# A change to a kernel

A Trainium2 kernel in Tile for eight cores. Each change is traced through the code before it is run; then its result is given, and at the end why.

## The inputs

From the reference program:

~~~python
D_MODEL = 1024
BATCH = 1
SEQ = 2048
DEPTH = 1
CTX_LEN = 256
GRID_W = 64
D_INNER = 2 * D_MODEL
W_POOL = D_INNER // 2
W_SSD = D_INNER - W_POOL
POOL_WINDOWS = (2, 4, 8, 16)
N_POOL_GROUPS = len(POOL_WINDOWS)
POOL_GROUP_W = W_POOL // N_POOL_GROUPS
SSD_HEADDIM = 64
SSD_HEADS = W_SSD // SSD_HEADDIM
SSD_GROUPS = 4
SSD_HEADS_PER_GROUP = SSD_HEADS // SSD_GROUPS
D_STATE = 128
D_CONV = 4
CONV_LEFT = D_CONV // 2
CHUNK = 128
N_DIR = 2
GN = SSD_GROUPS * D_STATE
CONV_DIM = W_SSD + 2 * GN
OFF_POOL_Z = W_POOL
OFF_SSD_Z = 2 * W_POOL
OFF_XBC = 2 * W_POOL + W_SSD
OFF_DT = OFF_XBC + CONV_DIM
PROJ_DIM = OFF_DT + N_DIR * SSD_HEADS
EPS = 1e-6
kernel_name = "hybrid_pool_ssd_prefix_dit_block"
_first_inputs = setup_float32
_narrow_inputs = setup_float32
~~~

The reference program's inputs, by name, type and shape, before any split over the cores:

~~~text
x: bfloat16 [1, 2048, 1024]
c: bfloat16 [1, 1024]
ctx: bfloat16 [1, 256, 1024]
c_ctx: bfloat16 [1024]
norm_w: bfloat16 [1, 1024]
w_ada: bfloat16 [1, 1024, 3072]
b_ada: bfloat16 [1, 3072]
w_in: bfloat16 [1, 1024, 5152]
conv_w: bfloat16 [1, 4, 2048]
conv_b: bfloat16 [1, 2048]
a_log: bfloat16 [1, 2, 16]
dt_bias: bfloat16 [1, 2, 16]
d_skip: bfloat16 [1, 16]
ssd_norm_w: bfloat16 [1, 1024]
pool_w: bfloat16 [1, 4, 256, 256]
pool_scale: bfloat16 [1, 1024]
w_out: bfloat16 [1, 2048, 1024]
final_norm_w: bfloat16 [1024]
~~~

## The kernel

This version passes the check below. Parts that the changes do not touch are left out, as marked.

~~~python
import ml_dtypes
import numpy as np
from concourse import bass, mybir
from concourse.libnrt import PhysicalAddress, get_dma_mask_from_physical, logical_to_physical_core_id
BF = mybir.dt.bfloat16
F32 = mybir.dt.float32
AF = mybir.ActivationFunctionType
OP = mybir.AluOpType
G8 = [list(range(8))]
ALL = ("core_a", "core_b", "hbm")
GRP = ("core_a", "core_b")
EPS = 1e-6
def input_shard_spec():
    return {
        "ctx": (None, ALL, None),
        "w_ada": (None, None, ALL),
        "b_ada": (None, ALL),
        "a_log": (None, None, GRP),
        "dt_bias": (None, None, GRP),
        "d_skip": (None, GRP),
        "pool_w": (None, GRP, None, "hbm"),
        "pool_scale": (None, ALL),
    }
def _tables():
    i = np.arange(128)
    ident = np.eye(128)
    uf = (i[:, None] <= i[None, :]).astype(np.float32)
    ub = (i[:, None] >= i[None, :]).astype(np.float32)
    cb = np.concatenate([ident, uf, ub], 1).astype(ml_dtypes.bfloat16)
    cf = np.concatenate([ident, uf, ub], 1).astype(np.float32)
    def box(n, w):
        m = np.zeros((n, n))
        for t in range(n):
            lo, hi = max(t - w // 2, 0), min(t + w - w // 2, n)
            m[lo:hi, t] = 1.0 / (hi - lo)
        return m
# ... lines 37 to 47 left out
def kernel(tc, ins, outs):
    nc = tc.nc
    out = outs[0]
    V, S, P, T = nc.vector, nc.scalar, nc.gpsimd, nc.tensor
    cb_np, cf_np, pool_np, hm_np = _tables()
    cb_d = nc.inline_tensor(cb_np, name="cb_table")
    cf_d = nc.inline_tensor(cf_np, name="cf_table")
    pool_d = nc.inline_tensor(pool_np, name="pool_table")
    half_d = nc.inline_tensor(hm_np, name="half_table")
    pid = nc.partition_id()
# ... lines 58 to 63 left out
    with contextlib.ExitStack() as es:
        big = es.enter_context(tc.tile_pool(name="big", bufs=1))
        sb = es.enter_context(tc.tile_pool(name="sb", bufs=1))
        dr = es.enter_context(tc.tile_pool(name="dr", bufs=1, space=bass.MemoryType.DRAM))
        ps = es.enter_context(tc.tile_pool(name="ps", bufs=1, space=bass.MemoryType.PSUM))
        def mm_ps(name="mm"):
            return ps.tile([128, 512], F32, name=name, tag="mm", bufs=4)
        def tr_ps(name="tr", dt=BF, n=1024):
            return ps.tile([128, n], dt, name=name, tag="tr", bufs=2)
        def sm_ps(name="sm"):
            return ps.tile([128, 512], F32, name=name, tag="sm", bufs=2)
        xc = big.tile([32, 1024], BF, name="xc", offset=130144)
        nc.sync.dma_start(out=xc[:], in_=ins["ctx"][0])
        rows1 = big.tile([27, 128], BF, name="rows1", offset=147552)
        S.dma_start(out=rows1[0:8, :], in_=ins["c"][0].rearrange("(k p) -> k p", p=128))
        S.dma_start(out=rows1[8:16, :], in_=ins["c_ctx"][:].rearrange("(k p) -> k p", p=128))
        S.dma_start(out=rows1[16:24, :], in_=ins["norm_w"][0].rearrange("(k p) -> k p", p=128))
        S.dma_start(out=rows1[24:27, :], in_=ins["b_ada"][0].rearrange("(k p) -> k p", p=128))
        cb = sb.tile([128, 384], BF, name="cb")
        nc.sync.dma_start(out=cb[:], in_=cb_d[:])
        xi = [big.tile([128, 1024], BF, name=f"xi{q}", offset=52800 + 2048 * q) for q in range(2)]
        for q in range(2):
            nc.sync.dma_start(out=xi[q][:], in_=x_in[0, bass.ds(pid * 128 + q * 1024, 128), :])
        wada = big.tile([128, 8, 384], BF, name="wada", offset=124000)
        nc.sync.dma_start(out=wada[:], in_=ins["w_ada"][0].rearrange("(k p) c -> p k c", p=128))
        warm = sb.tile([1, 8], F32, name="warm")
        V.memset(warm[:], 0.0)
        S.activation(warm[:], warm[:], AF.Silu)
        ident = cb[:, 0:128]
        cf = big.tile([128, 384], F32, name="cf", offset=144480)
        wu = big.tile([128, 8, 256], BF, name="wu", offset=115808)
        wraw = big.tile([128, 8, 904], BF, name="wraw", offset=66560)
        dtb_in = sb.tile([1, 8], BF, name="dtb_in")
        nc.sync.dma_start(out=dtb_in[:], in_=ins["dt_bias"][:].rearrange("a d h -> a (d h)"))
        al_in = sb.tile([128, 8], BF, name="al_in")
        nc.sync.dma_start(out=al_in[:], in_=ins["a_log"][:].rearrange("a d h -> (a d h)").partition_broadcast(128))
        dsk_in = sb.tile([128, 4], BF, name="dsk_in")
        nc.sync.dma_start(out=dsk_in[:], in_=ins["d_skip"][0].partition_broadcast(128))
        hmask = sb.tile([128, 2], F32, name="hmask")
        nc.sync.dma_start(out=hmask[:], in_=half_d[bass.ds(half * 128, 128), :])
        nc.sync.dma_start(out=cf[:], in_=cf_d[:])
        w_k = w_in[0].rearrange("(k p) c -> p k c", p=128)
        wdt32 = big.tile([128, 8, 32], BF, name="wdt32", offset=147040)
# ... lines 107 to 110 left out
        rows2 = big.tile([21, 128], BF, name="rows2", offset=147808)
# ... lines 112 to 116 left out
        P.dma_start(out=rows2[8:12, :], in_=cw[:, bass.ds(g * 128 + 1024, 128)])
        P.dma_start(out=rows2[12:16, :], in_=cw[:, bass.ds(g * 128 + 1536, 128)])
# ... lines 119 to 127 left out
        P.dma_start(out=rows2[20:21, :], in_=ins["pool_scale"][:])
        nwr = sb.tile([128, 256], BF, name="nwr")
        P.dma_start(
            out=nwr[:], in_=ins["ssd_norm_w"][0, bass.ds(g * 256, 256)].partition_broadcast(128)
        )
        cbr = sb.tile([128, 256], BF, name="cbr")
        V.memset(cbr[:], 0.0)
        P.dma_start(out=cbr[0:1, :], in_=cbias[bass.ds(g * 256, 256)].rearrange("(j p) -> j p", j=1))
        nc.sync.dma_start(out=wraw[:, :, 648:776], in_=w_k[:, :, bass.ds(g * 128 + 4608, 128)])
        wlin = big.tile([128, 2, 128], BF, name="wlin", offset=146528)
        ptab = sb.tile([128, 384], BF, name="ptab")
        ones_f = big.tile([128, 128], F32, name="ones_f", offset=146016)
        P.memset(ones_f[:], 1.0)
        ones_b = sb.tile([128, 128], BF, name="ones_b")
        P.memset(ones_b[:], 1.0)
        t1 = tr_ps("t1")
        T.transpose(t1[:, 0:27], rows1[:], ident[0:27, 0:27])
        cols1 = sb.tile([128, 27], F32, name="cols1")
        V.tensor_copy(cols1[:], t1[:, 0:27])
        silc = sb.tile([128, 2, 8], BF, name="silc")
# ... lines 148 to 158 left out
        modo = sb.tile([128, 3, 2], F32, name="modo")
# ... lines 160 to 165 left out
        hms = big.tile([128, 9, 8, 132], BF, name="hms", offset=148576)
        hcT = big.tile([128, 8, 32], BF, name="hcT", offset=65088)
        junk = [big.tile([128, 1024], BF, name=f"junk{q}", offset=o) for q, o in ((0, 63040), (1, 140384))]
        xn = [big.tile([128, 1024], BF, name=f"xn{q}", offset=56896 + 2048 * q) for q in range(3)]
        ss = [sb.tile([128, 1], F32, name=f"ss{q}") for q in range(3)]
        rs = [sb.tile([128, 1], F32, name=f"rs{q}") for q in range(3)]
        def rsqrt(dst, x, n=2):
            np_, w = x.shape[0], x.shape[1]
            uid[0] += 1
            hx = sb.tile([128, w], F32, name=f"rq_h{uid[0]}", tag=f"rq_h{w}", bufs=2)
            y = sb.tile([128, w], F32, name=f"rq_y{uid[0]}", tag=f"rq_y{w}", bufs=2)
            t = sb.tile([128, w], F32, name=f"rq_t{uid[0]}", tag=f"rq_t{w}", bufs=2)
# ... lines 178 to 181 left out
            for i in range(n):
# ... lines 183 to 187 left out
                V.scalar_tensor_tensor(dst if i == n - 1 else y, t, 1.5, y, OP.add, OP.mult)
        def norm_rows(src, dst, np_, j):
            if j == 0:
                V.scalar_tensor_tensor(
                    junk[1][0:np_, :], src, 1.0 / 1024.0, src, OP.mult, OP.mult, accum_out=ss[j][0:np_, :]
                )
            else:
                S.activation(junk[0][0:np_, :], src, AF.Square, scale=1.0 / 32.0, accum_out=ss[j][0:np_, :])
            V.tensor_scalar(ss[j][0:np_, :], ss[j][0:np_, :], EPS, None, OP.add)
            rsqrt(rs[j][0:np_, :], ss[j][0:np_, :])
            V.tensor_scalar(dst, src, rs[j][0:np_, :], None, OP.mult)
# ... lines 199 to 224 left out
        modv = sb.tile([128, 24, 2], F32, name="modv")
        hmA = big.tile([128, 8, 8, 132], BF, name="hmA", offset=0)
        hmB = big.tile([128, 8, 8, 132], BF, name="hmB", offset=16896)
        hmc = big.tile([128, 8, 8, 32], BF, name="hmc", offset=132192)
        with tc.collective(
            replica_groups=G8, shared_outs=[modv[:], hmA[:], hmc[:]], sems=3, stream="in"
        ) as cc:
# ... lines 232 to 248 left out
            )
            cc.wait_inc(cc.sems[0], i0, acquire=[modv[:]])
            cc.wait_inc(cc.sems[1], i1, acquire=[hmc[:]])
            cc.wait_inc(cc.sems[2], i2, acquire=[hmA[:]])
        sh_b = sb.tile([128, 8, 2], BF, name="sh_b")
        V.tensor_copy(sh_b[:], modv[:, 0:8, :])
        A = sb.tile([128, 2, 8], F32, name="A")
        for c_ in range(2):
            V.scalar_tensor_tensor(A[:, c_, :], modv[:, 8:16, c_], 1.0, cols1[:, 16:24], OP.add, OP.mult)
        V.tensor_copy(
            wraw[:, :, 0:8].rearrange("p k (d h) -> p k d h", d=2),
            wdt32[:].rearrange("p k (d h) -> p k d h", d=2)[:, :, :, bass.ds(g * 4, 4)],
        )
        wctx = big.tile([128, 8, 384], BF, name="wctx", offset=81024)
        wdtc = big.tile([128, 8, 8], BF, name="wdtc", offset=148064)
        wlat = big.tile([128, 8, 904], BF, name="wlat", offset=101344)
        V.tensor_tensor(
            wdtc[:], wraw[:, :, 0:8], A[:, 1, :].unsqueeze(2).broadcast_to([128, 8, 8]), OP.mult
        )
        for k in range(8):
            S.activation(wctx[:, k, :], wraw[:, k, 264:648], AF.Copy, scale=A[:, 1, k : k + 1])
        S.dma_start(out=wu[:], in_=w_k[:, :, bass.ds(g * 256, 256)])
        S.dma_start(out=wlin[:], in_=ins["pool_w"][0, 0].rearrange("(k p) c -> p k c", p=128))
        S.dma_start(out=wraw[:, :, 776:904], in_=w_k[:, :, bass.ds(pid * 128 + 1024, 128)])
        S.dma_start(out=ptab[:], in_=pool_d[bass.ds(g * 128, 128), :])
        wo = big.tile([128, 16, 1024], BF, name="wo", offset=33792)
        wo_d = ins["w_out"][0].rearrange("(k p) c -> p k c", p=128)
        for j in range(8):
            S.dma_start(out=wo[:, j * 2 : j * 2 + 2, :], in_=wo_d[:, j * 2 : j * 2 + 2, :])
        hmn = big.tile([128, 8, 256], BF, name="hmn", offset=136288)
        V.tensor_copy(hmn[:].rearrange("p k (r t) -> p r k t", r=8), hmc[:])
        for k in range(8):
            V.tensor_scalar(wlat[:, k, 0:264], wraw[:, k, 0:264], A[:, 0, k : k + 1], None, OP.mult)
        for k in range(8):
            V.tensor_scalar(wlat[:, k, 264:776], wraw[:, k, 264:776], A[:, 0, k : k + 1], None, OP.mult)
        bcol_ps = sm_ps("bcol_ps")
        ccols = [264, 392, 520, 648, 776]
        for j, c0 in enumerate(ccols):
            for k in range(8):
                T.matmul(
                    bcol_ps[:, j * 2 : j * 2 + 2],
                    wraw[:, k, c0 : c0 + 128],
                    sh_b[:, k, :],
                    start=(k == 0),
                    stop=(k == 7),
                )
        bcol = sb.tile([128, 5, 2], F32, name="bcol")
        V.tensor_copy(bcol[:], bcol_ps[:, 0:10])
        brow_ps = sm_ps("brow_ps")
        for c0, n, c_, o0 in ((0, 8, 0, 0), (0, 8, 1, 8), (8, 256, 0, 16)):
            for k in range(8):
                T.matmul(
                    brow_ps[0:1, o0 : o0 + n],
                    sh_b[:, k, c_ : c_ + 1],
                    wraw[:, k, c0 : c0 + n],
                    start=(k == 0),
                    stop=(k == 7),
                )
        brow_zs = sb.tile([128, 264], BF, name="brow_zs")
        V.memset(brow_zs[:], 0.0)
        V.tensor_copy(brow_zs[0:1, 8:264], brow_ps[0:1, 16:272])
        dtrow = sb.tile([1, 2, 8], F32, name="dtrow")
        V.tensor_tensor(
            dtrow[:],
            brow_ps[0:1, 0:16].rearrange("p (c m) -> p c m", c=2),
            dtb_in[:].unsqueeze(1).broadcast_to([1, 2, 8]),
            OP.add,
        )
        dtb_ps = sm_ps("dtb_ps")
        T.matmul(dtb_ps[:, 0:16], ones_f[0:1, :], dtrow[:].rearrange("p c m -> p (c m)"), start=True, stop=True)
        dtb = sb.tile([128, 2, 8], F32, name="dtb")
        V.tensor_copy(dtb[:], dtb_ps[:, 0:16])
        hal = sb.tile([128, 8, 4], BF, name="hal")
        P.tensor_copy(hal[:, :, 0:2], hmA[:, 7, :, 128:130])
        P.tensor_copy(hal[:, :, 2:3], hmA[:, 0, :, 130:131])
        t2 = tr_ps("t2")
        T.transpose(t2[:, 0:21], rows2[:], ident[0:21, 0:21])
        cols2 = sb.tile([128, 21], F32, name="cols2")
        V.tensor_copy(cols2[:], t2[:, 0:21])
        diag = big.tile([128, 16, 128], BF, name="diag", offset=97248)
        dcol = [[k * 2 for k in range(4)], [k * 2 + 1 for k in range(4)], [8, 9, 10, 11], [12, 13, 14, 15]]
        for ti in range(4):
            for k in range(4):
                j = dcol[ti][k]
                V.tensor_scalar(diag[:, ti * 4 + k, :], ident, cols2[:, j : j + 1], None, OP.mult)
        cbcol = [cols2[:, 16 + ti : 17 + ti] for ti in range(4)]
        diagd = sb.tile([128, 4, 128], BF, name="diagd")
        dsk = sb.tile([128, 4], F32, name="dsk")
        V.tensor_copy(dsk[:], dsk_in[:])
        for h in range(4):
            V.tensor_scalar(diagd[:, h, :], ident, dsk[:, h : h + 1], None, OP.mult)
        a8 = sb.tile([128, 8], F32, name="a8")
        grow = sb.tile([128, 1024], BF, name="grow")
        for kk in range(2):
            gp = mm_ps("gp")
            for k in range(4):
                dg = big.tile([128, 128], BF, name=f"dg{kk}{k}", offset=142432 + 256 * (k % 2))
                V.tensor_scalar(dg[:], ident, modv[:, 16 + kk * 4 + k, 0:1], None, OP.mult)
                T.matmul(gp[:, k * 128 : k * 128 + 128], ones_b[:], dg[:], start=True, stop=True)
            S.copy(grow[:, kk * 512 : kk * 512 + 512], gp[:])
        uT = [big.tile([128, 1027], BF, name=f"uT{t}", offset=87296 + 2080 * t) for t in range(4)]
        uTc = [big.tile([128, 259], BF, name=f"uTc{t}", offset=95616 + 544 * t) for t in range(3)]
        for t in range(3):
            P.memset(uTc[t][:, 0:2], 0.0)
            P.memset(uTc[t][:, 258:259], 0.0)
            pc = mm_ps("pc")
            for k in range(8):
                T.matmul(
                    pc[:, 0:256],
                    wctx[:, k, t * 128 : t * 128 + 128],
                    hmn[:, k, :],
                    start=(k == 0),
                    stop=(k == 7),
                )
            V.tensor_scalar(uTc[t][:, 2:258], pc[:, 0:256], bcol[:, t, 1:2], None, OP.add)
        dtv = sb.tile([128, 10, 8], F32, name="dtv")
        zs = sb.tile([128, 8, 256], BF, name="zs")
        for i in range(10):
            pz = mm_ps("pz")
            for k in range(8):
                if i < 2:
                    T.matmul(
                        pz[:, 0:8], hmn[:, k, i * 128 : i * 128 + 128], wdtc[:, k, :], start=(k == 0), stop=(k == 7)
                    )
                else:
                    T.matmul(
                        pz[:, 0:264], hmA[:, i - 2, k, 0:128], wlat[:, k, 0:264], start=(k == 0), stop=False
                    )
            if i >= 2:
                T.matmul(pz[:, 0:264], ones_b[:], brow_zs[:], start=False, stop=True)
            V.tensor_tensor(dtv[:, i, :], pz[:, 0:8], dtb[:, 1 if i < 2 else 0, :], OP.add)
            if i >= 2:
                S.activation(zs[:, i - 2, :], pz[:, 8:264], AF.Silu)
        dta = sb.tile([128, 10, 8], F32, name="dta")
        e_ = sb.tile([128, 10, 8], F32, name="e_")
        lg = sb.tile([128, 10, 8], F32, name="lg")
        po = sb.tile([128, 10, 8], F32, name="po")
        mk = sb.tile([128, 10, 8], mybir.dt.uint32, name="mk")
        dt = sb.tile([128, 10, 8], F32, name="dt")
        adt = sb.tile([128, 10, 8], F32, name="adt")
# ... lines 389 to 406 left out
        ac = sb.tile([128, 20, 8], F32, name="ac")
        V.tensor_copy(ac[:], ac_ps[:, 0:160])
        tot = ac[:, 10:20, :]
        dcy = sb.tile([128, 10, 8], F32, name="dcy")
        S.activation(dcy[:], tot, AF.Exp)
        tmp = sb.tile([128, 10, 8], F32, name="tmp")
        wst = sb.tile([128, 10, 8], F32, name="wst")
# ... lines 414 to 417 left out
        tots = sb.tile([128, 8, 8], F32, name="tots")
        V.tensor_copy(tots[:, :, 0:4], tot[:, 9:1:-1, 0:4])
        V.tensor_copy(tots[:, :, 4:8], tot[:, 2:10, 4:8])
        aft = sb.tile([128, 9, 8], F32, name="aft")
# ... lines 422 to 425 left out
        wend = sb.tile([128, 8, 8], F32, name="wend")
        V.tensor_tensor(wend[:, :, 0:4], aft[:, 7::-1, 0:4], wst[:, 2:10, 0:4], OP.mult)
        V.tensor_tensor(wend[:, :, 4:8], aft[:, 0:8, 4:8], wst[:, 2:10, 4:8], OP.mult)
        lnd = sb.tile([128, 8, 8], F32, name="lnd")
        acl = sb.tile([128, 8, 8], F32, name="acl")
        V.tensor_scalar(lnd[:], dt[:, 2:10, :], 1e-38, None, OP.max)
        S.activation(lnd[:], lnd[:], AF.Ln)
        V.tensor_tensor(acl[:], ac[:, 2:10, :], lnd[:], OP.subtract)
        acT_ps = ps.tile([128, 512], F32, name="acT_ps", tag="sm", bufs=2)
        T.transpose(acT_ps[0:64, 0:128], ac[:, 2:10, :].rearrange("p c m -> p (c m)"), cf[:, 0:128])
        acT = sb.tile([64, 128], F32, name="acT")
        V.tensor_copy(acT[:], acT_ps[0:64, 0:128])
        eaT = big.tile([64, 128], BF, name="eaT", offset=148192)
        S.activation(eaT[:], acT[:], AF.Exp)
        ea_d = dr.tile([64, 128], BF, name="ea_d")
        nc.sync.dma_start(out=ea_d[:], in_=eaT[:])
        ac_d = dr.tile([64, 128], F32, name="ac_d")
        nc.sync.dma_start(out=ac_d[:], in_=acT[:])
        for j in range(16):
            V.tensor_tensor(wo[:, j, :], wo[:, j, :], grow[:], OP.mult)
        P.tensor_copy(hms[:, 8, 0, 131:132], wo[:, 15, 0:1])
        with tc.collective(replica_groups=G8, shared_outs=[hmB[:]], sems=1, stream="in2") as cc:
            i3 = cc.remote_dma_broadcast_einops(
                hmB[:].rearrange("p r k t -> p r (k t)"),
# ... lines 450 to 490 left out
        SC = [big.tile([128, 2, 8, 128], BF, name=f"SC{i}", offset=sc_o[i]) for i in range(8)]
        ar_o = [132192, 136288, 140384, 144480, 148576, 87296, 91392, 132192]
        segs = {}
        def decay(i):
            AR = big.tile([128, 8, 128], F32, name=f"AR{i}", offset=ar_o[i])
            nc.sync.dma_start(
                out=AR[:].rearrange("p m l -> p (m l)"),
                in_=ac_d[i * 8 : i * 8 + 8, :].rearrange("m l -> (m l)").partition_broadcast(128),
            )
            nc.sync.dma_start(
                out=SC[i][:, 1].rearrange("p m l -> p (m l)"),
                in_=ea_d[i * 8 : i * 8 + 8, :].rearrange("m l -> (m l)").partition_broadcast(128),
            )
            for m in range(8):
                V.tensor_scalar(
                    AR[:, m, :], AR[:, m, :], acl[:, i, m : m + 1], lnd[:, i, m : m + 1], OP.subtract, OP.min
                )
            segs[i] = AR
        def decay_exp(i):
            S.activation(SC[i][:, 0], segs[i][:], AF.Exp, bias=zc[:])
        for i in range(5):
            decay(i)
        BT = sb.tile([128, 10, 128], BF, name="BT")
        CT = sb.tile([128, 8, 128], BF, name="CT")
        xt = sb.tile([128, 10, 256], BF, name="xt")
        Bt = sb.tile([128, 10, 128], BF, name="Bt")
        def conv_ch(t, src, o, n, dst):
            pv = mm_ps("pv")
            for k in range(4):
                T.matmul(pv[:, 0:n], diag[:, t * 4 + k, :], src[:, o + k : o + k + n], start=(k == 0), stop=(k == 3))
            S.activation(dst, pv[:, 0:n], AF.Silu, bias=cbcol[t])
        def conv_tok(src, o, i):
            pv = mm_ps("pvt")
            for t in range(2):
# ... lines 525 to 548 left out
        for j in range(2):
# ... lines 550 to 552 left out
            V.tensor_copy(Bt[:, j * 5 : j * 5 + 5, :], tb[:, 0:640])
        def weigh(eng, dst, i, w):
            eng.tensor_tensor(
                dst.rearrange("p (d h c) -> p d h c", d=2, h=4),
                xt[:, i, :].rearrange("p (h c) -> p h c", h=4).unsqueeze(1).broadcast_to([128, 2, 4, 64]),
                w.rearrange("p (d h) -> p d h", d=2).unsqueeze(3).broadcast_to([128, 2, 4, 64]),
                OP.mult,
            )
        xw = [
            big.tile([128, 512], BF, name=f"xw{i}", offset=(119904 + 1024 * i if i < 2 else 152672 + 1024 * (i - 2)))
            for i in range(10)
        ]
        for i in range(10):
            weigh(P if i >= 2 else V, xw[i][:], i, wst[:, i, :])
        hctx = sb.tile([128, 512], F32, name="hctx")
        def bcast8(ap):
            return ap.unsqueeze(2).broadcast_to([128, 8, 64])
        def v8(ap):
            return ap.rearrange("p (m c) -> p m c", m=8)
        with tc.high_priority():
            for s_ in range(2):
# ... lines 574 to 578 left out
                else:
                    dcx = sb.tile([128, 8], F32, name="dcx")
# ... lines 581 to 584 left out
            wsel = sb.tile([128, 8, 4], F32, name="wsel")
            asel = sb.tile([128, 4], F32, name="asel")
# ... lines 587 to 589 left out
            for i in range(8):
                xe = big.tile([128, 256], BF, name=f"xe{i}", offset=162912 + 512 * (i % 2))
# ... lines 592 to 598 left out
            htmp = sb.tile([128, 256], F32, name="htmp")
            esel = sb.tile([128, 256], BF, name="esel")
# ... lines 601 to 607 left out
            ercv = big.tile([128, 8, 256], BF, name="ercv", offset=119904)
# ... lines 609 to 613 left out
        for k in range(8):
            V.tensor_scalar(wlat[:, k, 776:904], wraw[:, k, 776:904], A[:, 0, k : k + 1], None, OP.mult)
        zp = sb.tile([128, 2048], BF, name="zp")
        def nat(a, n):
            return half * (2 * n) + n * a if a < 2 else (1 - half) * (2 * n) + n * (a - 2)
        for a in range(4):
            src = hmA if a < 2 else hmB
            pz = mm_ps("pzp")
            for k in range(8):
                T.matmul(
                    pz[:],
                    wlat[:, k, 776:904],
                    src[:, 4 * (a % 2) : 4 * (a % 2) + 4, k, 0:128],
                    start=(k == 0),
# ... lines 628 to 630 left out
        wuT = big.tile([128, 2, 1024], BF, name="wuT", offset=119904)
# ... lines 632 to 638 left out
        wul = big.tile([128, 8, 128], BF, name="wul", offset=160864)
        for kk in range(2):
# ... lines 641 to 656 left out
        vA = big.tile([128, 16, 128], BF, name="vA", offset=115808)
        for b in range(4):
            src, r0 = (hmA if b < 2 else hmB), (b % 2) * 4
            pv = mm_ps("pva")
            for j in range(4):
                for k in range(8):
# ... lines 663 to 668 left out
                    )
            S.copy(vA[:, b * 4 : b * 4 + 4, :], pv[:])
        zc = sb.tile([128, 1], F32, name="zc")
        V.tensor_scalar(zc[:], zp[:, bass.ds(nat(3, 512), 1)], 0.0, 0.0, OP.min, OP.max)
        for i in range(5):
            decay_exp(i)
# ... lines 675 to 677 left out
        def masked(i):
            gps = sm_ps("gps")
            T.matmul(gps[:, 0:128], BT[:, 2 + i, :], CT[:, i, :], start=True, stop=True)
            Gm = big.tile([128, 2, 128], BF, name=f"Gm{i}", offset=163936 + 512 * (i % 2))
            V.tensor_tensor(
                Gm[:],
                gps[:, 0:128].unsqueeze(1).broadcast_to([128, 2, 128]),
                cb[:, 128:384].rearrange("p (d l) -> p d l", d=2),
                OP.mult,
            )
            sv = SC[i][:, 0].rearrange("p (d h) l -> p d h l", d=2)
            V.tensor_tensor(sv, sv, Gm[:].unsqueeze(2).broadcast_to([128, 2, 4, 128]), OP.mult)
            (P if i >= 4 else V).tensor_tensor(
                SC[i][:, 1], SC[i][:, 1], CT[:, i : i + 1, :].broadcast_to([128, 8, 128]), OP.mult
            )
        dcp = sb.tile([128, 8, 8], F32, name="dcp")
        V.tensor_copy(dcp[:, :, 0:4], dcy[:, 2:10, 0:4])
        V.tensor_copy(dcp[:, :, 4:8], dcy[:, 9:1:-1, 4:8])
        hb = big.tile([128, 8, 512], BF, name="hb", offset=144480)
        with tc.high_priority():
            hcur = sb.tile([128, 512], F32, name="hcur0", tag="hcur", bufs=2)
            V.tensor_copy(hcur[:], hctx[:])
            oth = g * 2 + 1 - half
            V.tensor_copy(
                hcur[:].rearrange("p (d c) -> p d c", d=2)[:, bass.ds(1 - half, 1), :],
                ercv[:, bass.ds(oth, 1), :],
            )
            for s_ in range(8):
                P.tensor_copy(hb[:, s_, 0:256], hcur[:, 0:256])
                P.tensor_copy(hb[:, 7 - s_, 256:512], hcur[:, 256:512])
                if s_ == 7:
                    break
                pst = sm_ps("pst")
                T.matmul(pst[:, 0:256], Bt[:, 2 + s_, :], xw[2 + s_][:, 0:256], start=True, stop=True)
                T.matmul(pst[:, 256:512], Bt[:, 9 - s_, :], xw[9 - s_][:, 256:512], start=True, stop=True)
                hnew = sb.tile([128, 512], F32, name=f"hcur{s_ + 1}", tag="hcur", bufs=2)
                V.tensor_tensor(v8(hnew[:]), v8(hcur[:]), bcast8(dcp[:, s_, :]), OP.mult)
                V.tensor_tensor(hnew[:], hnew[:], pst[:], OP.add)
                hcur = hnew
        for i in range(8):
            masked(i)
        rb = big.tile([128, 64, 32], BF, name="rb", offset=0)
        nv = big.tile([128, 64, 32], BF, name="nv", offset=4096)
        tB = big.tile([128, 16, 128], BF, name="tB", offset=8192)
        psnd = big.tile([128, 2, 8, 128], BF, name="psnd", offset=16896)
        prcv = big.tile([128, 2, 8, 128], BF, name="prcv", offset=20992)
        def pool_branch():
            for b in range(4):
                for half_, dst in ((0, rb), (1, nv)):
# ... lines 727 to 782 left out
        xo = [big.tile([128, 1024], BF, name=f"xo{q}", offset=25088 + 2048 * q) for q in range(2)]
# ... lines 784 to 789 left out
        fw = big.tile([128, 1024], BF, name="fw", offset=29184)
        nc.sync.dma_start(out=fw[:], in_=ins["final_norm_w"][:].partition_broadcast(128))
        def ssd_round(q, snd):
            gts = []
            gs = sb.tile([128, 2, 4], F32, name="gs", tag="gs", bufs=2)
            for j in range(4):
                i = q * 4 + j
                py = sm_ps("py")
# ... lines 798 to 807 left out
                gt = big.tile([128, 256], BF, name=f"gt{i}", offset=31232 + 512 * j)
                V.tensor_tensor(gt[:], py[:, 0:256], zs[:, i, :], OP.mult)
                jg = big.tile([128, 256], BF, name=f"jg{i}", offset=33280)
# ... lines 811 to 814 left out
            for j in range(4):
# ... lines 816 to 823 left out
                )
        def out_pool(q):
            po_ = [mm_ps("po") for _ in range(2)]
            for n in range(2):
                T.matmul(po_[n][:], ident, xo[q][:, n * 512 : n * 512 + 512], start=True, stop=False)
                for r in range(8):
                    T.matmul(po_[n][:], prcv[:, q, r, :], wo[:, r, n * 512 : n * 512 + 512], start=False, stop=False)
            return po_
        def finish(q, rcv, po_):
            jk = big.tile([128, 1024], BF, name=f"jk{q}", offset=140384)
            ot = big.tile([128, 1024], BF, name=f"ot{q}", offset=(142432, 138336)[q])
# ... lines 835 to 845 left out
            fs = sb.tile([128, 2], F32, name=f"fs{q}")
            fr = sb.tile([128, 2], F32, name=f"fr{q}")
# ... lines 848 to 862 left out
            og = big.tile([128, 8, 1024], BF, name=f"og{q}", offset=(66560, 144480)[q])
# ... lines 864 to 893 left out
        for q in range(2):
            snd = big.tile([128, 2, 8, 64], BF, name=f"snd{q}", offset=12288 + 2048 * q)
            rcv = big.tile([128, 2, 8, 64], BF, name=f"rcv{q}", offset=160864 + 2048 * q)
# ... lines 897 to 906 left out
~~~

## The check

Each version is built for the chip and then run in the instruction-level simulator with its race detector on. The run must end, and the outputs must be finite and agree with the reference within bounds. A version can fail by a data race, a semaphore race, a deadlock, NaN or inf, wrong values, a read of memory that it has not written, or a refusal by the build. The simulator fills memory that was never written with NaN and refuses most reads of bytes that still belong to an earlier tile. Tile gives a tile its slot at its first write; tiles of one tag take their slots in the order in which the code first writes them, while other ready work may be reordered; a deadlock over slots is found when the kernel is built. The race detector takes semaphore waits and drains, with what follows from them, as order. Queue order serves between TensorE's matmuls and transposes, except in the row-tile case below; on another engine it does not order a compute instruction's write after an earlier compute instruction's read, whatever the distance. It also counts as data races, when nothing orders them, two engines on one PSUM bank and 32-partition quadrant, reads included; two matmuls from different row tiles of one tiling mode into one bank and quadrant; and two Pool instructions in which different Q7 cores both read or both write the same 16 partitions, the cores being counted from each operand's start partition. A wait on an engine's compute instruction covers its earlier compute instructions. Most reads of SBUF or PSUM bytes last written under another tensor's name are refused, padding included.

## Change 1, to the kernel above

~~~diff
--- before.py
+++ after.py
@@ -74,13 +74,13 @@
             return ps.tile([128, 512], F32, name=name, tag="sm", bufs=2)
         xc = big.tile([32, 1024], BF, name="xc", offset=130144)
         nc.sync.dma_start(out=xc[:], in_=ins["ctx"][0])
+        cb = sb.tile([128, 384], BF, name="cb")
+        S.dma_start(out=cb[:], in_=cb_d[:])
         rows1 = big.tile([27, 128], BF, name="rows1", offset=147552)
         S.dma_start(out=rows1[0:8, :], in_=ins["c"][0].rearrange("(k p) -> k p", p=128))
         S.dma_start(out=rows1[8:16, :], in_=ins["c_ctx"][:].rearrange("(k p) -> k p", p=128))
         S.dma_start(out=rows1[16:24, :], in_=ins["norm_w"][0].rearrange("(k p) -> k p", p=128))
         S.dma_start(out=rows1[24:27, :], in_=ins["b_ada"][0].rearrange("(k p) -> k p", p=128))
-        cb = sb.tile([128, 384], BF, name="cb")
-        nc.sync.dma_start(out=cb[:], in_=cb_d[:])
         xi = [big.tile([128, 1024], BF, name=f"xi{q}", offset=52800 + 2048 * q) for q in range(2)]
         for q in range(2):
             nc.sync.dma_start(out=xi[q][:], in_=x_in[0, bass.ds(pid * 128 + q * 1024, 128), :])
@@ -134,7 +134,7 @@
         V.memset(cbr[:], 0.0)
         P.dma_start(out=cbr[0:1, :], in_=cbias[bass.ds(g * 256, 256)].rearrange("(j p) -> j p", j=1))
         nc.sync.dma_start(out=wraw[:, :, 648:776], in_=w_k[:, :, bass.ds(g * 128 + 4608, 128)])
-        wlin = big.tile([128, 2, 128], BF, name="wlin", offset=146528)
+        wlin = sb.tile([128, 2, 128], BF, name="wlin")
         ptab = sb.tile([128, 384], BF, name="ptab")
         ones_f = big.tile([128, 128], F32, name="ones_f", offset=146016)
         P.memset(ones_f[:], 1.0)
@@ -250,74 +250,127 @@
             cc.wait_inc(cc.sems[0], i0, acquire=[modv[:]])
             cc.wait_inc(cc.sems[1], i1, acquire=[hmc[:]])
             cc.wait_inc(cc.sems[2], i2, acquire=[hmA[:]])
-        sh_b = sb.tile([128, 8, 2], BF, name="sh_b")
-        V.tensor_copy(sh_b[:], modv[:, 0:8, :])
-        A = sb.tile([128, 2, 8], F32, name="A")
-        for c_ in range(2):
-            V.scalar_tensor_tensor(A[:, c_, :], modv[:, 8:16, c_], 1.0, cols1[:, 16:24], OP.add, OP.mult)
-        V.tensor_copy(
-            wraw[:, :, 0:8].rearrange("p k (d h) -> p k d h", d=2),
-            wdt32[:].rearrange("p k (d h) -> p k d h", d=2)[:, :, :, bass.ds(g * 4, 4)],
-        )
-        wctx = big.tile([128, 8, 384], BF, name="wctx", offset=81024)
-        wdtc = big.tile([128, 8, 8], BF, name="wdtc", offset=148064)
-        wlat = big.tile([128, 8, 904], BF, name="wlat", offset=101344)
-        V.tensor_tensor(
-            wdtc[:], wraw[:, :, 0:8], A[:, 1, :].unsqueeze(2).broadcast_to([128, 8, 8]), OP.mult
-        )
-        for k in range(8):
-            S.activation(wctx[:, k, :], wraw[:, k, 264:648], AF.Copy, scale=A[:, 1, k : k + 1])
-        S.dma_start(out=wu[:], in_=w_k[:, :, bass.ds(g * 256, 256)])
-        S.dma_start(out=wlin[:], in_=ins["pool_w"][0, 0].rearrange("(k p) c -> p k c", p=128))
-        S.dma_start(out=wraw[:, :, 776:904], in_=w_k[:, :, bass.ds(pid * 128 + 1024, 128)])
-        S.dma_start(out=ptab[:], in_=pool_d[bass.ds(g * 128, 128), :])
+        P.tensor_copy(wu[:, 0, 0:1], hms[:, 8, 0, 130:131])
+        nc.sync.dma_start(out=wu[:], in_=w_k[:, :, bass.ds(g * 256, 256)])
+        nc.sync.dma_start(out=wlin[:], in_=ins["pool_w"][0, 0].rearrange("(k p) c -> p k c", p=128))
+        nc.sync.dma_start(out=wraw[:, :, 776:904], in_=w_k[:, :, bass.ds(pid * 128 + 1024, 128)])
+        nc.sync.dma_start(out=ptab[:], in_=pool_d[bass.ds(g * 128, 128), :])
         wo = big.tile([128, 16, 1024], BF, name="wo", offset=33792)
         wo_d = ins["w_out"][0].rearrange("(k p) c -> p k c", p=128)
         for j in range(8):
-            S.dma_start(out=wo[:, j * 2 : j * 2 + 2, :], in_=wo_d[:, j * 2 : j * 2 + 2, :])
-        hmn = big.tile([128, 8, 256], BF, name="hmn", offset=136288)
-        V.tensor_copy(hmn[:].rearrange("p k (r t) -> p r k t", r=8), hmc[:])
-        for k in range(8):
-            V.tensor_scalar(wlat[:, k, 0:264], wraw[:, k, 0:264], A[:, 0, k : k + 1], None, OP.mult)
-        for k in range(8):
-            V.tensor_scalar(wlat[:, k, 264:776], wraw[:, k, 264:776], A[:, 0, k : k + 1], None, OP.mult)
-        bcol_ps = sm_ps("bcol_ps")
-        ccols = [264, 392, 520, 648, 776]
-        for j, c0 in enumerate(ccols):
+            nc.sync.dma_start(out=wo[:, j * 2 : j * 2 + 2, :], in_=wo_d[:, j * 2 : j * 2 + 2, :])
+        with tc.manual_schedule(engines={mybir.EngineType.DVE, mybir.EngineType.PE}):
+            sh_b = sb.tile([128, 8, 2], BF, name="sh_b")
+            V.tensor_copy(sh_b[:], modv[:, 0:8, :])
+            A = sb.tile([128, 2, 8], F32, name="A")
+            for c_ in range(2):
+                V.scalar_tensor_tensor(A[:, c_, :], modv[:, 8:16, c_], 1.0, cols1[:, 16:24], OP.add, OP.mult)
+            wctx = big.tile([128, 8, 384], BF, name="wctx", offset=81024)
+            wdtc = big.tile([128, 8, 8], BF, name="wdtc", offset=148064)
+            wlat = big.tile([128, 8, 904], BF, name="wlat", offset=101344)
             for k in range(8):
-                T.matmul(
-                    bcol_ps[:, j * 2 : j * 2 + 2],
-                    wraw[:, k, c0 : c0 + 128],
-                    sh_b[:, k, :],
-                    start=(k == 0),
-                    stop=(k == 7),
-                )
-        bcol = sb.tile([128, 5, 2], F32, name="bcol")
-        V.tensor_copy(bcol[:], bcol_ps[:, 0:10])
-        brow_ps = sm_ps("brow_ps")
-        for c0, n, c_, o0 in ((0, 8, 0, 0), (0, 8, 1, 8), (8, 256, 0, 16)):
+                S.activation(wctx[:, k, 0:256], wraw[:, k, 264:520], AF.Copy, scale=A[:, 1, k : k + 1])
+            hmn = big.tile([128, 8, 256], BF, name="hmn", offset=136288)
+            V.tensor_copy(hmn[:].rearrange("p k (r t) -> p r k t", r=8), hmc[:])
             for k in range(8):
-                T.matmul(
-                    brow_ps[0:1, o0 : o0 + n],
-                    sh_b[:, k, c_ : c_ + 1],
-                    wraw[:, k, c0 : c0 + n],
-                    start=(k == 0),
-                    stop=(k == 7),
-                )
-        brow_zs = sb.tile([128, 264], BF, name="brow_zs")
-        V.memset(brow_zs[:], 0.0)
-        V.tensor_copy(brow_zs[0:1, 8:264], brow_ps[0:1, 16:272])
-        dtrow = sb.tile([1, 2, 8], F32, name="dtrow")
-        V.tensor_tensor(
-            dtrow[:],
-            brow_ps[0:1, 0:16].rearrange("p (c m) -> p c m", c=2),
-            dtb_in[:].unsqueeze(1).broadcast_to([1, 2, 8]),
-            OP.add,
-        )
-        dtb_ps = sm_ps("dtb_ps")
-        T.matmul(dtb_ps[:, 0:16], ones_f[0:1, :], dtrow[:].rearrange("p c m -> p (c m)"), start=True, stop=True)
-        dtb = sb.tile([128, 2, 8], F32, name="dtb")
-        V.tensor_copy(dtb[:], dtb_ps[:, 0:16])
+                V.tensor_scalar(wctx[:, k, 256:384], wraw[:, k, 520:648], A[:, 1, k : k + 1], None, OP.mult)
+            V.tensor_copy(
+                wraw[:, :, 0:8].rearrange("p k (d h) -> p k d h", d=2),
+                wdt32[:].rearrange("p k (d h) -> p k d h", d=2)[:, :, :, bass.ds(g * 4, 4)],
+            )
+            V.tensor_tensor(
+                wdtc[:], wraw[:, :, 0:8], A[:, 1, :].unsqueeze(2).broadcast_to([128, 8, 8]), OP.mult
+            )
+            for k in range(8):
+                V.tensor_scalar(wlat[:, k, 0:264], wraw[:, k, 0:264], A[:, 0, k : k + 1], None, OP.mult)
+            bcol_ps = sm_ps("bcol_ps")
+            ccols = [264, 392, 520, 648, 776]
+            for j, c0 in enumerate(ccols[0:3]):
+                for k in range(8):
+                    T.matmul(
+                        bcol_ps[:, j * 2 : j * 2 + 2],
+                        wraw[:, k, c0 : c0 + 128],
+                        sh_b[:, k, :],
+                        start=(k == 0),
+                        stop=(k == 7),
+                    )
+            bcol = sb.tile([128, 5, 2], F32, name="bcol")
+            V.tensor_copy(bcol[:, 0:3, :], bcol_ps[:, 0:6])
+            def bias_col(j):
+                bp = sm_ps("bp")
+                for k in range(8):
+                    T.matmul(
+                        bp[:, 0:2], wraw[:, k, ccols[j] : ccols[j] + 128], sh_b[:, k, :], start=(k == 0), stop=(k == 7)
+                    )
+                V.tensor_copy(bcol[:, j, :], bp[:, 0:2])
+            uT = [big.tile([128, 1027], BF, name=f"uT{t}", offset=87296 + 2080 * t) for t in range(4)]
+            uTc = [big.tile([128, 259], BF, name=f"uTc{t}", offset=95616 + 544 * t) for t in range(3)]
+            for t in range(3):
+                P.memset(uTc[t][:, 0:2], 0.0)
+                P.memset(uTc[t][:, 258:259], 0.0)
+                pc = mm_ps("pc")
+                for k in range(8):
+                    T.matmul(
+                        pc[:, 0:256],
+                        wctx[:, k, t * 128 : t * 128 + 128],
+                        hmn[:, k, :],
+                        start=(k == 0),
+                        stop=(k == 7),
+                    )
+                V.tensor_scalar(uTc[t][:, 2:258], pc[:, 0:256], bcol[:, t, 1:2], None, OP.add)
+            brow_ps = sm_ps("brow_ps")
+            for c0, n, c_, o0 in ((0, 8, 0, 0), (0, 8, 1, 8), (8, 256, 0, 16)):
+                for k in range(8):
+                    T.matmul(
+                        brow_ps[0:1, o0 : o0 + n],
+                        sh_b[:, k, c_ : c_ + 1],
+                        wraw[:, k, c0 : c0 + n],
+                        start=(k == 0),
+                        stop=(k == 7),
+                    )
+            brow_zs = sb.tile([128, 264], BF, name="brow_zs")
+            V.memset(brow_zs[:], 0.0)
+            V.tensor_copy(brow_zs[0:1, 8:264], brow_ps[0:1, 16:272])
+            dtrow = sb.tile([1, 2, 8], F32, name="dtrow")
+            V.tensor_tensor(
+                dtrow[:],
+                brow_ps[0:1, 0:16].rearrange("p (c m) -> p c m", c=2),
+                dtb_in[:].unsqueeze(1).broadcast_to([1, 2, 8]),
+                OP.add,
+            )
+            dtb_ps = sm_ps("dtb_ps")
+            T.matmul(dtb_ps[:, 0:16], ones_f[0:1, :], dtrow[:].rearrange("p c m -> p (c m)"), start=True, stop=True)
+            dtb = sb.tile([128, 2, 8], F32, name="dtb")
+            V.tensor_copy(dtb[:], dtb_ps[:, 0:16])
+            for k in range(8):
+                V.tensor_scalar(wlat[:, k, 264:776], wraw[:, k, 264:776], A[:, 0, k : k + 1], None, OP.mult)
+            bias_col(3)
+            dtv = sb.tile([128, 10, 8], F32, name="dtv")
+            zs = sb.tile([128, 8, 256], BF, name="zs")
+            for i in range(10):
+                pz = mm_ps("pz")
+                for k in range(8):
+                    if i < 2:
+                        T.matmul(
+                            pz[:, 0:8], hmn[:, k, i * 128 : i * 128 + 128], wdtc[:, k, :], start=(k == 0), stop=(k == 7)
+                        )
+                    else:
+                        T.matmul(
+                            pz[:, 0:264], hmA[:, i - 2, k, 0:128], wlat[:, k, 0:264], start=(k == 0), stop=False
+                        )
+                if i >= 2:
+                    T.matmul(pz[:, 0:264], ones_b[:], brow_zs[:], start=False, stop=True)
+                V.tensor_tensor(dtv[:, i, :], pz[:, 0:8], dtb[:, 1 if i < 2 else 0, :], OP.add)
+                if i >= 2:
+                    S.activation(zs[:, i - 2, :], pz[:, 8:264], AF.Silu)
+            grow = sb.tile([128, 1024], BF, name="grow")
+            for kk in range(2):
+                gp = mm_ps("gp")
+                for k in range(4):
+                    dg = big.tile([128, 128], BF, name=f"dg{kk}{k}", offset=142432 + 256 * (k % 2))
+                    V.tensor_scalar(dg[:], ident, modv[:, 16 + kk * 4 + k, 0:1], None, OP.mult)
+                    T.matmul(gp[:, k * 128 : k * 128 + 128], ones_b[:], dg[:], start=True, stop=True)
+                S.copy(grow[:, kk * 512 : kk * 512 + 512], gp[:])
         hal = sb.tile([128, 8, 4], BF, name="hal")
         P.tensor_copy(hal[:, :, 0:2], hmA[:, 7, :, 128:130])
         P.tensor_copy(hal[:, :, 2:3], hmA[:, 0, :, 130:131])
@@ -338,47 +391,6 @@
         for h in range(4):
             V.tensor_scalar(diagd[:, h, :], ident, dsk[:, h : h + 1], None, OP.mult)
         a8 = sb.tile([128, 8], F32, name="a8")
-        grow = sb.tile([128, 1024], BF, name="grow")
-        for kk in range(2):
-            gp = mm_ps("gp")
-            for k in range(4):
-                dg = big.tile([128, 128], BF, name=f"dg{kk}{k}", offset=142432 + 256 * (k % 2))
-                V.tensor_scalar(dg[:], ident, modv[:, 16 + kk * 4 + k, 0:1], None, OP.mult)
-                T.matmul(gp[:, k * 128 : k * 128 + 128], ones_b[:], dg[:], start=True, stop=True)
-            S.copy(grow[:, kk * 512 : kk * 512 + 512], gp[:])
-        uT = [big.tile([128, 1027], BF, name=f"uT{t}", offset=87296 + 2080 * t) for t in range(4)]
-        uTc = [big.tile([128, 259], BF, name=f"uTc{t}", offset=95616 + 544 * t) for t in range(3)]
-        for t in range(3):
-            P.memset(uTc[t][:, 0:2], 0.0)
-            P.memset(uTc[t][:, 258:259], 0.0)
-            pc = mm_ps("pc")
-            for k in range(8):
-                T.matmul(
-                    pc[:, 0:256],
-                    wctx[:, k, t * 128 : t * 128 + 128],
-                    hmn[:, k, :],
-                    start=(k == 0),
-                    stop=(k == 7),
-                )
-            V.tensor_scalar(uTc[t][:, 2:258], pc[:, 0:256], bcol[:, t, 1:2], None, OP.add)
-        dtv = sb.tile([128, 10, 8], F32, name="dtv")
-        zs = sb.tile([128, 8, 256], BF, name="zs")
-        for i in range(10):
-            pz = mm_ps("pz")
-            for k in range(8):
-                if i < 2:
-                    T.matmul(
-                        pz[:, 0:8], hmn[:, k, i * 128 : i * 128 + 128], wdtc[:, k, :], start=(k == 0), stop=(k == 7)
-                    )
-                else:
-                    T.matmul(
-                        pz[:, 0:264], hmA[:, i - 2, k, 0:128], wlat[:, k, 0:264], start=(k == 0), stop=False
-                    )
-            if i >= 2:
-                T.matmul(pz[:, 0:264], ones_b[:], brow_zs[:], start=False, stop=True)
-            V.tensor_tensor(dtv[:, i, :], pz[:, 0:8], dtb[:, 1 if i < 2 else 0, :], OP.add)
-            if i >= 2:
-                S.activation(zs[:, i - 2, :], pz[:, 8:264], AF.Silu)
         dta = sb.tile([128, 10, 8], F32, name="dta")
         e_ = sb.tile([128, 10, 8], F32, name="e_")
         lg = sb.tile([128, 10, 8], F32, name="lg")
@@ -430,7 +442,7 @@
         acl = sb.tile([128, 8, 8], F32, name="acl")
         V.tensor_scalar(lnd[:], dt[:, 2:10, :], 1e-38, None, OP.max)
         S.activation(lnd[:], lnd[:], AF.Ln)
-        V.tensor_tensor(acl[:], ac[:, 2:10, :], lnd[:], OP.subtract)
+        V.tensor_tensor(acl[:], lnd[:], ac[:, 2:10, :], OP.subtract)
         acT_ps = ps.tile([128, 512], F32, name="acT_ps", tag="sm", bufs=2)
         T.transpose(acT_ps[0:64, 0:128], ac[:, 2:10, :].rearrange("p c m -> p (c m)"), cf[:, 0:128])
         acT = sb.tile([64, 128], F32, name="acT")
@@ -441,8 +453,8 @@
         nc.sync.dma_start(out=ea_d[:], in_=eaT[:])
         ac_d = dr.tile([64, 128], F32, name="ac_d")
         nc.sync.dma_start(out=ac_d[:], in_=acT[:])
-        for j in range(16):
-            V.tensor_tensor(wo[:, j, :], wo[:, j, :], grow[:], OP.mult)
+        for j in range(8):
+            P.tensor_tensor(wo[:, j, :], wo[:, j, :], grow[:], OP.mult)
         P.tensor_copy(hms[:, 8, 0, 131:132], wo[:, 15, 0:1])
         with tc.collective(replica_groups=G8, shared_outs=[hmB[:]], sems=1, stream="in2") as cc:
             i3 = cc.remote_dma_broadcast_einops(
@@ -501,13 +513,10 @@
                 out=SC[i][:, 1].rearrange("p m l -> p (m l)"),
                 in_=ea_d[i * 8 : i * 8 + 8, :].rearrange("m l -> (m l)").partition_broadcast(128),
             )
-            for m in range(8):
-                V.tensor_scalar(
-                    AR[:, m, :], AR[:, m, :], acl[:, i, m : m + 1], lnd[:, i, m : m + 1], OP.subtract, OP.min
-                )
             segs[i] = AR
         def decay_exp(i):
-            S.activation(SC[i][:, 0], segs[i][:], AF.Exp, bias=zc[:])
+            for m in range(8):
+                S.activation(SC[i][:, 0, m, :], segs[i][:, m, :], AF.Exp, bias=nacl[:, i, m : m + 1])
         for i in range(5):
             decay(i)
         BT = sb.tile([128, 10, 128], BF, name="BT")
@@ -563,7 +572,7 @@
             for i in range(10)
         ]
         for i in range(10):
-            weigh(P if i >= 2 else V, xw[i][:], i, wst[:, i, :])
+            weigh(V, xw[i][:], i, wst[:, i, :])
         hctx = sb.tile([128, 512], F32, name="hctx")
         def bcast8(ap):
             return ap.unsqueeze(2).broadcast_to([128, 8, 64])
@@ -616,6 +625,7 @@
         zp = sb.tile([128, 2048], BF, name="zp")
         def nat(a, n):
             return half * (2 * n) + n * a if a < 2 else (1 - half) * (2 * n) + n * (a - 2)
+        bias_col(4)
         for a in range(4):
             src = hmA if a < 2 else hmB
             pz = mm_ps("pzp")
@@ -670,11 +680,15 @@
             S.copy(vA[:, b * 4 : b * 4 + 4, :], pv[:])
         zc = sb.tile([128, 1], F32, name="zc")
         V.tensor_scalar(zc[:], zp[:, bass.ds(nat(3, 512), 1)], 0.0, 0.0, OP.min, OP.max)
+        nacl = sb.tile([128, 8, 8], F32, name="nacl")
+        V.tensor_scalar(nacl[:], acl[:], zc[:], None, OP.add)
         for i in range(5):
             decay_exp(i)
         for i in range(5, 8):
             decay(i)
             decay_exp(i)
+        def carry(i):
+            P.tensor_tensor(SC[i][:, 1], SC[i][:, 1], CT[:, i : i + 1, :].broadcast_to([128, 8, 128]), OP.mult)
         def masked(i):
             gps = sm_ps("gps")
             T.matmul(gps[:, 0:128], BT[:, 2 + i, :], CT[:, i, :], start=True, stop=True)
@@ -686,10 +700,10 @@
                 OP.mult,
             )
             sv = SC[i][:, 0].rearrange("p (d h) l -> p d h l", d=2)
-            V.tensor_tensor(sv, sv, Gm[:].unsqueeze(2).broadcast_to([128, 2, 4, 128]), OP.mult)
-            (P if i >= 4 else V).tensor_tensor(
-                SC[i][:, 1], SC[i][:, 1], CT[:, i : i + 1, :].broadcast_to([128, 8, 128]), OP.mult
-            )
+            for d in range(2):
+                V.scalar_tensor_tensor(
+                    sv[:, d], sv[:, d], 3e38, Gm[:, d : d + 1, :].broadcast_to([128, 4, 128]), OP.min, OP.mult
+                )
         dcp = sb.tile([128, 8, 8], F32, name="dcp")
         V.tensor_copy(dcp[:, :, 0:4], dcy[:, 2:10, 0:4])
         V.tensor_copy(dcp[:, :, 4:8], dcy[:, 9:1:-1, 4:8])
@@ -703,8 +717,8 @@
                 ercv[:, bass.ds(oth, 1), :],
             )
             for s_ in range(8):
-                P.tensor_copy(hb[:, s_, 0:256], hcur[:, 0:256])
-                P.tensor_copy(hb[:, 7 - s_, 256:512], hcur[:, 256:512])
+                S.copy(hb[:, s_, 0:256], hcur[:, 0:256])
+                S.copy(hb[:, 7 - s_, 256:512], hcur[:, 256:512])
                 if s_ == 7:
                     break
                 pst = sm_ps("pst")
@@ -714,6 +728,10 @@
                 V.tensor_tensor(v8(hnew[:]), v8(hcur[:]), bcast8(dcp[:, s_, :]), OP.mult)
                 V.tensor_tensor(hnew[:], hnew[:], pst[:], OP.add)
                 hcur = hnew
+        for i in range(8):
+            carry(i)
+        for j in range(8, 16):
+            P.tensor_tensor(wo[:, j, :], wo[:, j, :], grow[:], OP.mult)
         for i in range(8):
             masked(i)
         rb = big.tile([128, 64, 32], BF, name="rb", offset=0)
~~~

### Trace

1. The hunks, in order.
 - `cb` is loaded earlier, on the ScalarE DMA queue.
 - `wlin` moves from `big` offset 146528 to `sb` (512 B).
 - A Pool copy of `hms[:, 8, 0, 130:131]` into `wu[:, 0, 0:1]` is added; loads of `wu`, `wlin`, `wraw` 776:904, `ptab` and `wo` move to the sync queue.
 - A `manual_schedule` block for DVE and PE holds reordered weight scaling, `bcol` columns 0-2, `pc`, `brow_ps`, `dtb_ps`, `bias_col(3)`, `pz` and `grow` (tags "sm", "mm").
 - `acl` changes sign; the scaling of `wo` goes to Pool, halves apart.
 - The `AR` subtract and min go; Exp takes bias `nacl` per m; `min` with 3e38 joins the mask multiply.
 - All `weigh` calls go to V; `bias_col(4)` comes before `pzp`; `hb` copies go to ScalarE; `carry` is split off on Pool.

2. `cb`, `wlin`. `cb` has the same name and shape [128, 384], with `ident` read from it after the load. `wlin` is written in full by its DMA and read only afterwards. Growth in `sb` is 512 + 256 (`nacl`) bytes. The total cannot be formed because allocations are left out. Freeing 146528..147040 in `big` puts nothing new there.

3. Is `hms[:, 8, 0, 130]` written before the Pool copy? Its writer lies in left-out lines (199 to 224). `hal` takes columns 128:130 and 130:131 of received blocks, so 130 is a halo column that senders fill, while 131 is the spare one. No printed line between the first collective and the second writes column 130, so if row 8 is sent whole, its column was filled earlier. The source expression of the send is left out too. The printed lines show no fault, but this stays the least visible read.

4. `wu` occupies 115808..119904. `wlat` is 101344 + 8·904·2 = 115808, so it ends there; `wada` starts at 124000. The Pool write and the DMA write hit one tile, and Tile's dependency tracking orders them; the DMA then covers every byte. The copy's source is ready before any sync work that could depend on it, so the sync queue has no cycle here.

5. `wo` is 33792..66560, over `xi`, `xn`, `junk0` and `hcT`. Those users precede it in code; the change alters the issuing queue and moves the loads ahead of the `sh_b` and `A` work. The sync queue then may stand until these are released, but the work that releases them comes earlier in the code. Later sync loads (`ea_d`, `AR`) are only delayed.

6. The manual block, slots of "sm" (2): `bcol_ps` first, `brow_ps` second, `dtb_ps` takes the slot after `V.tensor_copy(bcol[:, 0:3, :], bcol_ps[:, 0:6])`, and `bp` of `bias_col(3)` takes the slot of `brow_ps` after `dtrow` has read it. All these DVE reads stand before the next PE writer in code. Three columns of two give 6, matching 0:6.

7. "mm" (4): `pc` three times, `pz` ten, `gp` two. Trip i=0 of `pz` needs `hmn` and `wdtc`, both above; i=4 needs old slots freed by V's `dtv` and S's `zs`; i=9 likewise. ScalarE's `zs` waits on PE and on V's `dtv` read of the same bank, both before it in code. `dg` alternates 142432 and 142688: `dg02` waits for the matmul of `dg00`, which precedes it on PE. Fixing DVE and PE in this order makes no cycle. How the builder treats the block otherwise is not shown.

8. Operands in the block. `wctx` 0:256 comes from S, reading `wraw` 264:520, and 256:384 from V, reading 520:648: every column is written once, before `pc`. `wraw` 0:8 is filled from `wdt32` before `wdtc`, `wlat` and `brow_ps` read it. `uTc` for t=2 uses `bcol[:, 2, 1:2]`, in the copied part. Column 3 comes from `bias_col(3)`.

9. `bias_col(4)` reads `wraw` 776:904 after five `decay` calls. Could an `SC` tile lie over it? The line before it, the `wlat` 776:904 scaling, reads exactly those bytes in the same place, and nothing is written between. Its "sm" slot needs only `wraw` and `sh_b`, so later `pst` tiles are not blocked in a ring. Column 4 is then written before the `pzp` loop can use it.

10. The exponent. Before: min(AR − (ac − lnd), lnd), then Exp. Now `acl` = lnd − ac, `nacl` = `acl` + `zc`, with `zc` clamped to 0, and Exp(AR + nacl), the same argument without the cap. `segs[i][:, m, :]` is [128, 128], bias [128, 1]; m runs 0..7. `nacl` is assigned before the first call. `decay` for i=5..7 only loads.

11. The cap mattered where the mask is zero: there AR − ac can be large and positive, and Exp may overflow to inf in `SC`. Does inf · 0 give NaN? `V.scalar_tensor_tensor(sv[:, d], sv[:, d], 3e38, Gm..., OP.min, OP.mult)` takes the min first, and the Trainium skill states that VectorE computes in fp32 internally, so inf becomes 3e38 and 3e38 · 0 is 0. Unmasked entries keep an exponent at most lnd. Shapes: `sv[:, d]` [128, 4, 128] against a broadcast of [128, 1, 128]. An inf may sit in a buffer, yet none reaches an output.

12. Pool `carry`: SC[i][:, 1] is loaded by DMA and multiplied by `CT`; V touches row 0 only. Every Pool operand starts at partition 0, so each core keeps its own 16 partitions, as the Trainium skill states for Pool. For `wo`, rows 0..7 and 8..15 are each scaled once, before `out_pool`. The copy of `wo[:, 15, 0:1]` into column 131 now carries an unscaled value, in a spare column.

13. `hb` on ScalarE: 144480..152672 lies over AR3 and AR4, which ScalarE itself now reads last. Queue order does not protect that write after read. Tile tracks tile releases through all accessors, and generates the semaphores; the same kind of reuse on one engine occurs in `rq_h` with two buffers on V. `hcur` slots wait for S instead of Pool. It closes by Tile's tracking.

14. `weigh` on V for i ≥ 2 writes 152672..160864 over `hms`, after its sends; only the engine differs, and tracking covers it.

15. No step leads to a certain failure. The riskiest new access is the uncapped Exp whose inf reaches `masked`, closed by `OP.min` before `OP.mult`; next is the read of `hms` column 130, whose writer is unseen. The forecast is a pass.

Verdict before the run: it passes the check (chance of passing: 77 in 100).

### Result

The version produced NaN or inf.

~~~text
concourse.bass_interp.WorkerFailure: Worker process crashed during simulation: 2 (exit code 1), 3 (exit code 1), 5 (exit code 1)
Worker 2 raised bass_rust.NonfiniteError: dt.float32@AR0_861_set+256:[[1024, 128], [1, 128]]_acted has 3871 nonfinite elements, 23.626708984375%
(The other workers' errors are in this exception's `raised`, and on stderr.)
~~~

## Trying a fix

Worker 2 reports 3871 nonfinite elements in the result of an activation that reads `AR0`; 3871 of 128·128 is the printed 23.63%. Offset 256 with row step 1024 names `m` = 2 of `decay_exp(0)`. There Exp takes AR + `nacl`, that is AR − `ac` + `lnd`. On the masked side of the diagonal AR exceeds the partition's own `ac`, and past about 88 fp32 Exp overflows. Change 1 removed the `min` with `lnd` from `decay`. The 3e38 `min` that step 11 relies on runs in `masked`, after the activation result has already been refused. The bound must act before Exp. Capping AR at `ac[:, 2 + i, :]` gives at most `lnd` after the bias and keeps the subtraction in Exp. Placed in `decay`, it serves all eight tiles.

~~~diff
--- before.py
+++ after.py
@@ -514,4 +514,5 @@
                 in_=ea_d[i * 8 : i * 8 + 8, :].rearrange("m l -> (m l)").partition_broadcast(128),
             )
+            V.tensor_tensor(AR[:], AR[:], ac[:, 2 + i, :].unsqueeze(2).broadcast_to([128, 8, 128]), OP.min)
             segs[i] = AR
         def decay_exp(i):
~~~

min(AR, `ac`) − `ac` + `lnd` equals the old capped argument up to rounding, so Exp stays near or below `dt` and finite, while the kept entries are unchanged. `ac` is fp32 [128, 20, 8], with rows 2 to 9 serving the eight tiles; no space is added. Tile orders load, min and Exp. The later 3e38 bound becomes harmless. The risk is a fault behind the first one, in `masked`, `carry` or the `hb` copies, or a use of `ac` in left-out lines. Chance of passing: 82 in 100.

The patched version passed the check.

The run confirms that with AR bounded by `ac` ahead of Exp the check finds no nonfinite result in any of the eight tiles, and that nothing hidden fails behind it (the message named only tile 0, `m` = 2); the patched version was not run on a chip. The patch cures the fault and adds no order beyond the new instruction's own data. It gives up part of the change: `decay` again has a VectorE pass over `AR`, one instruction per tile. The 3e38 `OP.min` in `masked` is now redundant and could go.

## Why change 1 failed

The check rejects a nonfinite value in the result of an activation, whether or not the value reaches an output. Before the change, the `OP.subtract, OP.min` pass in `decay` kept the argument of Exp at or below `lnd`. A clamp on what Exp has already written cannot replace it.

On a chip only the checker's objection would be missing: VectorE computes in fp32 internally, as the Trainium skill states, so `OP.min` turns an inf into 3e38 and the zero mask makes it 0 (not run).

The trace in hindsight. Step 11 went wrong. It asked "Does inf · 0 give NaN?", found the overflow, and closed on "An inf may sit in a buffer, yet none reaches an output." That assumed only outputs are judged, although the check lists "NaN or inf" as a failure by itself, apart from its demand that the outputs be finite. Step 10 had already written "the same argument without the cap". The printed code calls `decay_exp(i)` before `masked` is even defined, so the clamp could not precede the result being checked. The printed lines do not give the size of the difference; the message shows that the overflow happens. Step 15 ranked this as the riskiest access and closed it by the same late clamp. The patched version passes with the bound moved ahead of Exp and the late clamp left in place.

Step 7 has i=4 wait for slots freed by V's `dtv` and S's `zs`. Counted from the three `pc` tiles, i=4 takes the slot of the `pz` of i=0, which only V reads; a slot that `zs` has read is first taken at i=6. The slip does no harm.

To carry over. When a change drops a cap in front of an activation such as Exp, even if it clamps the result afterwards, check the largest argument over masked entries too, since this check rejects an inf in the activation's own result.
